# A change to a kernel

A Trainium2 kernel in Tile. Each change is traced through the code before it is run; then its result is given, and at the end why.

## The inputs

From the reference program:

~~~python
D_MODEL = 2048
BATCH = 1
SEQ = 256
DEPTH = 1
CHUNK = 64
SWA_Q_HEADS = 16
SWA_KV_HEADS = 4
SWA_HEAD_DIM = 64
SWA_GROUP = SWA_Q_HEADS // SWA_KV_HEADS
WINDOW = 128
WINDOW_CHUNKS = WINDOW // CHUNK
BAND = (WINDOW_CHUNKS + 1) * CHUNK
SWA_Q_W = SWA_Q_HEADS * SWA_HEAD_DIM
SWA_KV_W = SWA_KV_HEADS * SWA_HEAD_DIM
GDN_HEADS = 8
GDN_HEAD_DIM = 128
GDN_W = GDN_HEADS * GDN_HEAD_DIM
CONV_WIDTH = 4
IN_SIZES = (SWA_Q_W, SWA_KV_W, SWA_KV_W, GDN_W, GDN_W, GDN_W, GDN_W,
            GDN_HEADS, GDN_HEADS, D_MODEL, D_MODEL)
IN_WIDTH = sum(IN_SIZES)
N_GROUPS = 4
EXPERTS_PER_GROUP = 8
N_EXPERTS = N_GROUPS * EXPERTS_PER_GROUP
TOP_K = 2
EXPERT_FF = 512
DEEPNORM_ALPHA = (2 * DEPTH) ** 0.25
DEEPNORM_BETA = (8 * DEPTH) ** -0.25
LN_EPS = 1e-5
RMS_EPS = 1e-6
NEG_INF = -1e30
kernel_name = 'hybrid_swa_gdn_hier_moe_deepnorm_adaln'
_first_inputs = setup_inputs
_narrow_inputs = setup_inputs
~~~

The reference program's inputs, by name, type and shape:

~~~text
x: float32 [1, 256, 2048]
c: float32 [1, 2048]
w_ada: float32 [1, 2048, 12288]
b_ada: float32 [1, 12288]
w_in: float32 [1, 2048, 9744]
conv_w: float32 [1, 4, 3072]
swa_sinks: float32 [1, 16]
gdn_a_log: float32 [1, 8]
gdn_dt_bias: float32 [1, 8]
gdn_norm_w: float32 [1, 128]
w_proj_a: float32 [1, 1024, 2048]
w_proj_b: float32 [1, 1024, 2048]
w_out: float32 [1, 2048, 2048]
ln1_g: float32 [1, 2048]
ln1_b: float32 [1, 2048]
w_router_group: float32 [1, 2048, 4]
b_router_group: float32 [1, 4]
w_router_expert: float32 [1, 2048, 32]
b_router_expert: float32 [1, 32]
w_gate_up: float32 [1, 32, 2048, 1024]
w_down: float32 [1, 32, 512, 2048]
ln2_g: float32 [1, 2048]
ln2_b: float32 [1, 2048]
~~~

## The kernel

This version passes the check below. Parts that the changes do not touch are left out, as marked.

~~~python
import math
from contextlib import ExitStack
import concourse.bass as bass
import concourse.tile as tile
from concourse import mybir
from concourse.bass import ds
from concourse._compat import with_exitstack
F32 = mybir.dt.float32
F32R = mybir.dt.float32r
AF = mybir.ActivationFunctionType
ALU = mybir.AluOpType
AX = mybir.AxisListType
PSUM = bass.MemoryType.PSUM
P = 128
D = 2048
KT = D // P
S = 256
NT = S // P
CH = 64
HQ = 16
GH = 8
HG = 4
NE = 32
EPG = 8
NGRP = 4
FF = 512
CAP = 64
ALPHA = 2.0 ** 0.25
LN_EPS = 1e-5
RMS_EPS = 1e-6
NW1 = 4
LATE = 6
NW2 = 7
PER = (1.5, 1.5, 1.3, 0.7)
ADA = (0.3, 1.0, 1.0, 0.8, 0.6, 0.3)
_C = {}
# ... lines 37 to 41 left out
CW = _o
_S = {}
# ... lines 44 to 48 left out
SW = _o
@with_exitstack
def tile_block(ctx: ExitStack, tc: tile.TileContext, A: dict, out: bass.AP, dbg=None, upto=99):
    nc = tc.nc
    V, SC, G, T = nc.vector, nc.scalar, nc.gpsimd, nc.tensor
    MUL, ADD, SUB = ALU.mult, ALU.add, ALU.subtract
    cp = ctx.enter_context(tc.tile_pool(name="cp", bufs=1))
    wp = ctx.enter_context(tc.tile_pool(name="wp", bufs=4))
    def wload(src):
        w = wp.tile([P, 2048], F32, tag="w", name="w")
        nc.sync.dma_start(w, src)
        return w
    def dump(name, ap):
        if dbg is not None:
            dbg(name, ap)
    cst = cp.tile([P, CW], F32, name="cst")
    sml = cp.tile([P, SW], F32, name="sml")
    rows = cp.tile([20, 512], F32, name="rows")
    nc.scalar.dma_start(sml, A["small"])
    nc.scalar.dma_start(cst, A["cst"])
    nc.scalar.dma_start(rows[0:4, :], A["b24"][4:8, :])
    nc.scalar.dma_start(rows[4:20, :], A["lnr"])
    def C(n):
        o, w = _C[n]
        return cst[:, o:o + w]
    def SM(n):
        o, w = _S[n]
        return sml[:, o:o + w]
    ident, ones = C("ident"), C("ones")
    epsl = cp.tile([P, 1], F32, name="epsl")
    epsr = cp.tile([P, 1], F32, name="epsr")
    G.memset(epsl, LN_EPS)
    G.memset(epsr, RMS_EPS)
    def ln_stats(src, nm):
        st = cp.tile([P, 4, 6], F32, tag="st", name=f"st{nm}", bufs=2)
        for j in range(4):
            V.bn_stats(st[:, j, :], src[:, j * 512:(j + 1) * 512])
        mv = cp.tile([P, 2], F32, tag="mv", name=f"mv{nm}", bufs=4)
        V.bn_aggr(mv, st)
        rs = cp.tile([P, 1], F32, tag="rs", name=f"rs{nm}", bufs=4)
        SC.activation(rs, mv[:, 1:2], AF.Sqrt, bias=epsl)
        V.reciprocal(rs, rs)
        return mv[:, 0:1], rs
    def ln_affine(dst, src, mu, rs, g, b, cols):
        V.scalar_tensor_tensor(dst[:, cols], src[:, cols], mu, g[:, cols], op0=SUB, op1=MUL)
        V.scalar_tensor_tensor(dst[:, cols], dst[:, cols], rs, b[:, cols], op0=MUL, op1=ADD)
    csil = cp.tile([P, KT], F32, name="csil")
    SC.activation(csil, SM("c"), AF.Silu)
    crep = cp.tile([P, KT, 32], F32, name="crep")
    V.tensor_copy(crep, csil.unsqueeze(2).to_broadcast([P, KT, 32]))
    sh2c = cp.tile([P, KT], F32, name="sh2c")
    sc2c = cp.tile([P, KT], F32, name="sc2c")
    R = "right"
    pre = ExitStack()
    up = ExitStack()
    ps_w = pre.enter_context(tc.tile_pool(name="ps_w", bufs=2, space=PSUM))
    ps_a = pre.enter_context(tc.tile_pool(name="ps_a", bufs=1, space=PSUM))
    ps_g = pre.enter_context(tc.tile_pool(name="ps_g", bufs=5, space=PSUM))
    r1 = pre.enter_context(tc.tile_pool(name="r1", bufs=1, side=R))
    gd = up.enter_context(tc.tile_pool(name="gd", bufs=1, side=R))
    r2 = up.enter_context(tc.tile_pool(name="r2", bufs=1, side=R))
    def pg(nm):
        return ps_g.tile([P, 512], F32, tag="g", name=nm)
    def spread(p, src, q):
        n = src.shape[0]
        T.matmul(p, ident[:n, q:q + 1].to_broadcast([n, p.shape[0]]), src, start=True, stop=True)
    def ada_first():
        pa = ps_a.tile([P, 512], F32, tag="ada", name="ada1")
# ... lines 117 to 121 left out
        for j in range(4):
            T.matmul(pa[32 * j:32 * j + 32, :], ident[:20, j:j + 1].to_broadcast([20, 32]), rows,
                     start=False, stop=True)
        mr = cp.tile([P, 512], F32, tag="mr", name="mr1")
        SC.copy(mr, pa)
        mod_cols(mr, sc1c, 1.0)
    mrs = {}
    def ada_steps(which):
        for i in which:
            acc = r1.tile([P, D], F32, tag="acc", name=f"acc{i}")
# ... lines 132 to 139 left out
            pa = ps_a.tile([P, 512], F32, tag="ada", name=f"ada{i}")
            late = range(KT - LATE, KT) if i == 5 else ()
            for j in range(4):
                T.matmul(pa[32 * j:32 * j + 32, :], ones[:, :32], acc[:, 512 * j:512 * j + 512],
                         start=True, stop=not late)
            for k in late:
                yield
# ... lines 147 to 150 left out
            mr = cp.tile([P, 512], F32, tag="mr2" if i == 2 else "mr", name=f"mr{i}")
            SC.copy(mr, pa)
            mrs[i] = mr
            if i in (0, 3, 4):
                mod_cols(mr, {0: sh1c, 3: sh2c, 4: sc2c}[i], float(i == 4))
            yield
    ada = ada_steps((2, 3, 4, 5))
    def mod_cols(mr, dst, add1):
        p = pg("mc")
        for m in range(4):
            T.transpose(p[:, m * P:(m + 1) * P], mr[:, m * P:(m + 1) * P], ident)
        src = p.rearrange("p (m j r) -> p j m r", m=4, j=4)[:, :, :, 0]
        V.tensor_scalar(dst.rearrange("p (j m) -> p j m", j=4), src, 1.0, float(add1), op0=MUL, op1=ADD)
    uh = r2.tile([P, KT, S], F32R, name="uh")
    ul = r2.tile([P, KT, S], F32R, name="ul")
    sh1c = cp.tile([P, KT], F32, name="sh1c")
    sc1c = cp.tile([P, KT], F32, name="sc1c")
    xT = r1.tile([P, KT, S], F32, tag="M0", name="xT")
    for t in range(NT):
        x0 = wp.tile([P, D], F32, tag="w", name=f"x0{t}")
        nc.sync.dma_start(x0, A["x"][t * P:(t + 1) * P, :])
        mu, rs = ln_stats(x0, f"a{t}")
        V.tensor_scalar(x0, x0, mu, rs, op0=SUB, op1=MUL)
        for kq in range(4):
            p = pg(f"xt{t}{kq}")
            for k in range(4):
                T.transpose(p[:, k * P:(k + 1) * P], x0[:, (4 * kq + k) * P:(4 * kq + k + 1) * P], ident)
            SC.copy(xT[:, 4 * kq:4 * kq + 4, t * P:(t + 1) * P], p.rearrange("p (k s) -> p k s", k=4))
    def fold(add):
        for k in range(KT):
            if add:
# ... lines 182 to 184 left out
                else:
                    V.tensor_scalar(xT[:, k, :], xT[:, k, :], sc1c[:, k:k + 1], sh1c[:, k:k + 1], op0=MUL, op1=ADD)
                SC.copy(uh[:, k, :], xT[:, k, :])
                V.tensor_tensor(ul[:, k, :], xT[:, k, :], uh[:, k, :].bitcast(F32), op=SUB)
            else:
# ... lines 190 to 194 left out
    def split(w, n=1024):
        h = r1.tile([P, n], F32R, tag="wh", name="wh", bufs=3)
        lo = r1.tile([P, n], F32R, tag="wl", name="wl", bufs=2)
        SC.copy(h, w)
        V.tensor_tensor(lo, w, h.bitcast(F32), op=SUB)
        return h, lo
    def mm3(p, a, b, first, last):
        T.matmul(p, a[0], b[0], start=first, stop=False)
        T.matmul(p, a[0], b[1], start=False, stop=False)
        T.matmul(p, a[1], b[0], start=False, stop=last)
    jobs, held = [], {}
    def pieces(todo):
        for m, use in todo:
            st = {}
            def prep(hf, m=m, st=st):
                if hf == 0:
                    st["w"] = wload(A["w_in"][m])
                return split(st["w"][:, hf * 1024:(hf + 1) * 1024])
            def fin(sp, hf, m=m, st=st, use=use):
                h, lo = sp
                if hf == 0:
                    st["p"] = ps_w.tile([P, 512], F32, tag="ws", name=f"ws{m}")
                p = st["p"]
                for k in range(8):
                    kk = slice(k * P, (k + 1) * P)
                    K = 8 * hf + k
                    mm3(p[:, :S], (h[:, kk], lo[:, kk]), (uh[:, K, :], ul[:, K, :]), K == 0, K == KT - 1)
                    if k % 2 and k < 7:
                        yield
                if hf:
                    use(p[:, :S])
            for hf in range(2):
                jobs.append((lambda hf=hf, prep=prep: prep(hf), lambda sp, hf=hf, fin=fin: fin(sp, hf)))
    def run(chain=None, per=1.0, adas=0.0, steps=None, drain=True, split_at=None):
        c = a = 0.0
# ... lines 230 to 233 left out
        for i, (_, fin) in enumerate(todo):
            cur, held["n"] = held["n"], (jobs[i + 1][0]() if i + 1 < len(jobs) else None)
            sub = fin(cur)
            for _ in range(4):
                c += per / 4
                while chain is not None and c >= 1.0:
                    c -= next(chain, None) or 1.0
                a += adas / 4
                while a >= 1.0:
                    next(steps if steps is not None else ada, None)
                    a -= 1.0
                next(sub, None)
            for _ in sub:
                pass
        del jobs[:len(todo)]
        if drain and chain is not None:
            for _ in chain:
                pass
    def hilo(h, lo, src):
        SC.copy(h, src)
        V.tensor_tensor(lo, src, h.bitcast(F32), op=SUB)
    beta = gd.tile([P, NT, GH], F32, name="beta")
    cum = gd.tile([P, NT, GH], F32, name="cum")
    ecum = gd.tile([P, NT, GH], F32, name="ecum")
    kdw = gd.tile([P, NT, GH], F32, name="kdw")
    dec = gd.tile([P, 2 * NT, GH], F32, name="dec")
    def gates():
        gg = gd.tile([P, NT, GH], F32, name="gg")
        baT = gd.tile([16, S], F32, name="baT")
# ... lines 263 to 275 left out
        e1 = gd.tile([P, NT, GH], F32, name="e1")
        d1 = gd.tile([P, NT, GH], F32, name="d1")
        l1 = gd.tile([P, NT, GH], F32, name="l1")
        zz = gd.tile([P, NT, GH], F32, name="zz")
        ea = gd.tile([P, GH], F32, name="ea")
# ... lines 281 to 315 left out
    U = NT * HG
    g0s = [None, None]
    o_t = [None, None]
    def conv_todo(gi):
        g0s[gi] = r2.tile([P, 16, S], F32, tag=f"X{2 - gi}", name=f"G0{gi}")
        def use(m, ps):
            mi = 12 * gi + m
            y = g0s[gi][:, m, :]
            SC.activation(y, ps, AF.Copy, scale=conv[:, mi, 3:4])
            for sft in (1, 2, 3):
                V.scalar_tensor_tensor(y[:, sft:], ps[:, :S - sft], conv[:, mi, 3 - sft:4 - sft], y[:, sft:],
                                       op0=MUL, op1=ADD)
            if m % 4 == 3:
                SC.activation(g0s[gi][:, m - 3:m + 1, :], g0s[gi][:, m - 3:m + 1, :], AF.Silu)
        return [(20 + 12 * gi + m, lambda ps, m=m: use(m, ps)) for m in range(12)]
    def gdn(gi):
        h0 = gi * HG
# ... lines 333 to 335 left out
        g1 = r1.tile([P, 1024 + 7 * 512], F32, tag="G1", name=f"G1{gi}")
        vt = g1[:, 0:1024].rearrange("p (t h d) -> p t h d", t=NT, h=HG)
        b5 = [g1[:, 1024 + 512 * j:1536 + 512 * j] for j in range(7)]
        def u3(ap):
            return ap.rearrange("p (u i) -> p u i", u=U)
        def ub(ap):
            return ap.unsqueeze(1).to_broadcast([P, U, 64])
        nn = gd.tile([P, 2, NT, HG], F32, tag="nn", name=f"nn{gi}")
        rn = gd.tile([P, 2, NT, HG], F32, tag="rn", name=f"rn{gi}", bufs=2)
        scr = gd.tile([P, P], F32, tag="scr", name=f"scr{gi}")
        for t in range(NT):
# ... lines 347 to 354 left out
            yield
        SC.activation(nn, nn, AF.Sqrt, bias=epsr)
        V.reciprocal(rn, nn)
        wj = gd.tile([P, NT, HG], F32, tag="wj", name=f"wj{gi}")
        wk = gd.tile([P, NT, HG], F32, tag="wk", name=f"wk{gi}")
# ... lines 360 to 370 left out
        cg = gd.tile([P, NT, HG], F32, tag="cg", name=f"cg{gi}")
# ... lines 372 to 376 left out
        pr = pg(f"pr{gi}")
# ... lines 378 to 381 left out
        V.tensor_tensor(u3(dg), u3(pr), cgu, op=SUB)
# ... lines 383 to 402 left out
        lev = C("lev").rearrange("p (l i) -> p l i", l=6)
        def each(dst, L, Rr):
            for u in range(U):
                for c in range(2):
                    r = slice(64 * c, 64 * c + 64)
                    T.matmul(u3(dst)[r, u, :], u3(L)[r, u, :], Rr(u)[r, :], start=True, stop=True)
        for l in range(6):
            py = pg(f"py{gi}{l}")
            each(py, BT, (lambda u: C("id64")) if l == 0 else (lambda u: u3(Tm)[:, u, :]))
            V.tensor_tensor(u3(Y), u3(py), ub(lev[:, l, :]), op=MUL)
            yield
            prr = pg(f"prr{gi}{l}")
            each(prr, Y, (lambda u: C("id64")) if l == 0 else (lambda u: u3(Rm)[:, u, :]))
            if l == 0:
                G.tensor_tensor(u3(Tm), ub(C("id64")), u3(Y), op=SUB)
                V.tensor_tensor(u3(Rm), ub(C("id64")), u3(prr), op=SUB)
            else:
                if l < 5:
                    pt = pg(f"ptt{gi}{l}")
                    each(pt, Rm, lambda u: u3(Y)[:, u, :])
                    V.tensor_tensor(Tm, Tm, pt, op=SUB)
                V.tensor_tensor(Rm, Rm, prr, op=SUB)
            yield
        f = lambda ap: ap.rearrange("p (h d) -> p h d", h=HG)
        X, Vn, St = f(b5[0]), f(b5[1]), f(b5[5])
        o = gd.tile([P, NT, HG, P], F32, tag="o", name=f"o{gi}", bufs=2)
        o_t[gi] = o
        for ci in range(2 * NT):
# ... lines 431 to 449 left out
            for h in range(HG):
                T.matmul(p2_[r, h, :], u3(Rm)[r, t * HG + h, :], xs[:, h, :], start=True, stop=True)
            SC.copy(Vn[r], p2_[r])
            yield
            if ci < 2 * NT - 1:
# ... lines 455 to 470 left out
        ssq = gd.tile([P, NT, HG], F32, tag="ssq", name=f"ssq{gi}")
        rq = gd.tile([P, NT, HG], F32, tag="rq", name=f"rq{gi}")
# ... lines 473 to 477 left out
        V.tensor_tensor(ssq, ssq, rq, op=MUL)
        SC.activation(ssq, ssq, AF.Sqrt, bias=epsr, scale=1.0 / 128)
        V.reciprocal(ssq, ssq)
        V.tensor_tensor(ssq, ssq, rq, op=MUL)
# ... lines 482 to 484 left out
    at = {}
    oh, ol = [None, None], [None, None]
    def attn_todo():
        def to(i):
            return lambda ps: SC.copy(a0[:, i, :], ps)
        return [(i, to(i)) for i in range(12)]
    def attn_bias():
        shr1 = gd.tile([P, KT, 32], F32, name="shr1")
        V.tensor_copy(shr1, sh1c.unsqueeze(2).to_broadcast([P, KT, 32]))
        bc = gd.tile([P, 4], F32, name="bc")
        for q in (2, 0, 1):
# ... lines 496 to 503 left out
            bs = gd.tile([P, 512], F32, tag="bs", name=f"bs{q}")
            SC.copy(bs, pb)
            pc = pg(f"qc{q}")
            for m in range(4):
# ... lines 508 to 519 left out
    def attn_soft(kv):
# ... lines 521 to 531 left out
        mx = r2.tile([P, NT, 4], F32, tag="mx", name=f"mx{kv}", bufs=2)
# ... lines 533 to 538 left out
        nm = r2.tile([P, NT, 4], F32, tag="nm", name=f"nm{kv}", bufs=2)
        es = r2.tile([P, NT, 4], F32, tag="es", name=f"es{kv}", bufs=2)
# ... lines 541 to 549 left out
        sm_ = r2.tile([P, NT, 4], F32, tag="sm", name=f"sm{kv}", bufs=2)
        yield
        for h in range(4):
            b, hb = h // 2, h % 2
            for r0, t, src, k0, k1 in ((0, 0, s0[:, h, :], 0, 64), (64, 0, s0[:, h, :], 0, 128),
                                       (0, 1, s1[b][:, hb, :], 0, 192), (64, 1, s1[b][:, hb, :], 64, 256)):
                SC.activation(Pt[r0:r0 + 64, h, t * P + k0:t * P + k1], src[r0:r0 + 64, k0:k1], AF.Exp,
                              bias=nm[r0:r0 + 64, t, h:h + 1], scale=64 ** -0.5,
                              accum_out=sm_[r0:r0 + 64, t, h:h + 1])
# ... lines 559 to 565 left out
        at[kv] = Pt
        yield
    def attn_out(g):
        for h in range(4):
            po = pg(f"po{g}{h}")
            for half in range(2):
# ... lines 572 to 575 left out
                PT = r2.tile([P, 384], F32, tag="PT", name=f"PT{kv}{h}", bufs=2)
                (SC.copy if half else V.tensor_copy)(PT, pt[:, :384])
                yield
                o = po[64 * half:64 * half + 64, :]
# ... lines 580 to 583 left out
    def attn():
        at["P"] = r1.tile([P, 3, 1536], F32, tag="G1", name="attP")
        oo = r1.tile([P, 2, 8, S], F32R, tag="M0", name="oA")
        oh[0], ol[0] = oo[:, 0], oo[:, 1]
        for g in range(2):
            yield from attn_soft(2 * g)
            yield from attn_soft(2 * g + 1)
            yield from attn_out(g)
    def seq(*gens):
        for x in gens:
            yield from x
    a0 = r2.tile([P, KT, S], F32, tag="X1", name="a0")
# ... lines 596 to 605 left out
    szT = gd.tile([P, 8, S], F32, name="szT")
    def tz(j):
        def f(ps):
            SC.copy(szT[:, j, :], ps)
            if j == 7:
                SC.activation(szT, szT, AF.Silu)
        return f
# ... lines 613 to 617 left out
    mga = r2.tile([P, KT, S], F32, tag="X2", name="mga")
    mh = ml = None
    def proj_todo(ab, use):
        late = []
        for m in range(KT):
            st = {}
            def sig(ps, m=m, st=st):
                st["g"] = gd.tile([P, S], F32, tag="gt", name=f"gt{ab}_{m}", bufs=3)
                SC.activation(st["g"], ps, AF.Sigmoid)
            def prep(m=m):
                if m % 2 == 0:
                    wpj[0] = wload(A["w_pab"][8 * ab + m // 2])
                return split(wpj[0][:, (m % 2) * 1024:(m % 2 + 1) * 1024])
            def fin(sp, m=m, st=st):
                h, lo = sp
                p = ps_w.tile([P, 512], F32, tag="ws", name=f"pp{ab}{m}")
                for k in range(8):
                    kk = slice(k * P, (k + 1) * P)
                    mm3(p[:, :S], (h[:, kk], lo[:, kk]), (oh[ab][:, k, :], ol[ab][:, k, :]), k == 0, k == 7)
                    if k % 2 and k < 7:
                        yield
                use(m, p[:, :S], st["g"])
# ... lines 640 to 644 left out
    def use_a(m, p, gt):
        V.tensor_tensor(mga[:, m, :], p, gt, op=MUL)
    def use_b(m, p, gt):
        V.tensor_tensor(gt, p, gt, op=MUL)
        V.tensor_tensor(gt, mga[:, m, :], gt, op=ADD)
        hilo(mh[:, m, :], ml[:, m, :], gt)
    proj_todo(0, use_a)
    run(gdn(1), PER[3], ADA[3])
    def out_b():
        oo = r2.tile([P, 2, 8, S], F32R, tag="X1", name="oB")
        oh[1], ol[1] = oo[:, 0], oo[:, 1]
        for j in range(8):
            p = pg(f"ot{j}")
            for t in range(NT):
                T.transpose(p[:, t * P:(t + 1) * P], o_t[j // HG][:, t, j % HG, :], ident)
            V.scalar_tensor_tensor(szT[:, j, :], p[:, :S], SM("nw"), szT[:, j, :], op0=MUL, op1=MUL)
            hilo(oh[1][:, j, :], ol[1][:, j, :], szT[:, j, :])
            yield
    mh = r1.tile([P, KT, S], F32R, tag="M0", name="mh")
    ml = r1.tile([P, KT, S], F32R, tag="G1", name="ml")
# ... lines 665 to 667 left out
    mo = ctx.enter_context(tc.tile_pool(name="mo", bufs=1, reuse_waits="tile"))
    x = [mo.tile([P, D], F32, name=f"x{t}") for t in range(NT)]
    for t in range(NT):
        nc.sync.dma_start(x[t], A["x"][t * P:(t + 1) * P, :])
    wm1 = ctx.enter_context(tc.tile_pool(name="wm1", bufs=NW1, reuse_waits="tile"))
    rwx = ExitStack()
    rw = rwx.enter_context(tc.tile_pool(name="rw", bufs=1, side=R, reuse_waits="tile"))
    ahead = []
    def load_ahead():
        n = len(ahead)
        w = wm1.tile([P, 2048], F32, tag="w1", name="w1")
        nc.sync.dma_start(w, A["w_gu"][(n % 2) * 8 + n // 2])
        ahead.append(w)
    def out_todo():
        for c in range(4):
            ps = []
            for q in range(4):
                st = {}
                def prep(hf, c=c, q=q, st=st):
                    if hf == 0:
                        st["w"] = wload(A["w_out"][4 * c + q])
                        if q == 3 and c in (0, 1):
                            load_ahead()
                    return split(st["w"][:, hf * 1024:(hf + 1) * 1024])
                def fin(sp, hf, c=c, q=q, ps=ps):
# ... lines 693 to 695 left out
                    for k2 in range(2):
                        k = 4 * q + 2 * hf + k2
                        kk = slice(k2 * 512, (k2 + 1) * 512)
                        for t in range(NT):
                            ts_ = slice(t * P, (t + 1) * P)
                            mm3(ps[t], (mh[:, k, ts_], ml[:, k, ts_]), (h[:, kk], lo[:, kk]), k == 0, k == KT - 1)
                            if 2 * k2 + t < 3:
                                yield
                    if q == 3 and hf == 1:
                        evac(c, ps)
                for hf in range(2):
                    jobs.append((lambda hf=hf, prep=prep: prep(hf), lambda sp, hf=hf, fin=fin: fin(sp, hf)))
    sb = mo.tile([P, NT, 4, 6], F32, name="sb")
    sx = mo.tile([P, NT, 4, 6], F32, name="sx")
    g2b = mo.tile([P, D], F32, name="g2b")
    xh = [mo.tile([P, D], F32, name=f"xh{t}") for t in range(NT)]
    L = mo.tile([P, NT, 36], F32, name="L")
    br = rw.tile([P, 36], F32, name="br")
    ncs = rw.tile([P, 36], F32, name="ncs")
    ws = rw.tile([P, KT, 36], F32, name="ws")
    gc = [rw.tile([P, 512], F32, tag="gc", name=f"gc{c}", bufs=2) for c in range(4)]
    l1 = []
    def g1_row(c):
        p = ps_w.tile([P, 512], F32, tag="ws", name=f"g1{c}")
        spread(p, mrs[2], 32 * c)
        SC.copy(gc[c], p)
    def router_prep():
        wr = SM("wr").rearrange("p (k c) -> p k c", k=KT)
        mod2 = rw.tile([P, KT, 2], F32, name="mod2")
# ... lines 725 to 727 left out
        pb = ps_w.tile([P, 512], F32, tag="ws", name="pbr")
        for k in range(KT):
            T.matmul(pb[:36, 0:2], wr[:, k, :], mod2[:, k, :], start=(k == 0), stop=(k == KT - 1))
        rc = rw.tile([36, 2], F32, name="rcol")
        V.tensor_copy(rc, pb[:36, 0:2])
        pb = ps_w.tile([P, 512], F32, tag="ws", name="pbr2")
# ... lines 734 to 738 left out
    def g2_rows():
        for c in range(4):
            p = ps_w.tile([P, 512], F32, tag="ws", name=f"g2{c}")
            spread(p, mrs[5], 32 * c)
            SC.copy(g2b[:, c * 512:(c + 1) * 512], p)
    def evac(c, ps):
        cs = slice(c * 512, (c + 1) * 512)
        for t in range(NT):
            mt = rw.tile([P, 512], F32, tag="mt", name=f"mt{c}{t}", bufs=2)
# ... lines 748 to 752 left out
        if c == 0:
            for q in (0, 4):
                w = wm1.tile([P, D], F32, tag="w1", name=f"l1{q}")
                nc.sync.dma_start(w, A["lnr"][q:q + 4, :].rearrange("a b -> (a b)").partition_broadcast(P))
                l1.append(w)
        if c == 1:
            while 4 not in mrs:
                next(ada)
            router_prep()
# ... lines 762 to 764 left out
    def both(sv, nm):
        mv = mo.tile([P, NT, 2], F32, name=f"mv{nm}")
        for t in range(NT):
            V.bn_aggr(mv[:, t, :], sv[:, t])
        rs = mo.tile([P, NT, 1], F32, name=f"rs{nm}")
        SC.activation(rs, mv[:, :, 1:2], AF.Sqrt, bias=epsl)
        V.reciprocal(rs, rs)
        return mv, rs
    mv, rs = both(sb, "b")
    pl = ps_w.tile([P, 512], F32, tag="ws", name="pl")
    for c in range(4):
        cs = slice(c * 512, (c + 1) * 512)
        uq = rw.tile([P, 4, S], F32, tag="uq", name=f"uq{c}", bufs=2)
        for t in range(NT):
# ... lines 779 to 782 left out
            for k in range(4):
                T.transpose(p[:, k * P:(k + 1) * P], x[t][:, (4 * c + k) * P:(4 * c + k + 1) * P], ident)
            SC.copy(uq[:, :, t * P:(t + 1) * P], p.rearrange("p (k s) -> p k s", k=4))
        for _ in range(2):
            next(ada, None)
        for k in range(4):
            K = 4 * c + k
            T.matmul(pl[:36, :S], ws[:, K, :], uq[:, k, :], start=(K == 0), stop=(K == KT - 1))
    lt = rw.tile([36, S], F32, name="lt")
    SC.copy(lt, pl[:36, :S])
    pl = ps_w.tile([P, 512], F32, tag="ws", name="plt")
    for t in range(NT):
# ... lines 795 to 801 left out
    nmr = mo.tile([P, NT, 1], F32, name="nmr")
    V.scalar_tensor_tensor(nmr, mv[:, :, 0:1], -1.0, rs, op0=MUL, op1=MUL)
    for t in range(NT):
        SC.activation(xh[t], x[t], AF.Identity, bias=nmr[:, t], scale=rs[:, t])
    for _ in ada:
        pass
    g2_rows()
    rwx.close()
    pre.close()
    dump("L", L.rearrange("p t c -> p (t c)"))
    ps_gu = ctx.enter_context(tc.tile_pool(name="ps_gu", bufs=2, space=PSUM, reuse_waits="tile"))
    ps_d = ctx.enter_context(tc.tile_pool(name="ps_d", bufs=2, space=PSUM, reuse_waits="tile"))
    ps_m = ctx.enter_context(tc.tile_pool(name="ps_m", bufs=2, space=PSUM, reuse_waits="tile"))
    def pm(nm):
        return ps_m.tile([P, 512], F32, tag="m", name=nm)
    mo = ctx.enter_context(tc.tile_pool(name="moe", bufs=1, reuse_waits="tile"))
    def sm_tile(n, nm):
        return mo.tile([P, NT, n], F32, name=nm)
    def b3(ap, n):
        return ap.to_broadcast([P, NT, n])
    def tied_max(src, n, dn, nm):
        mxv = sm_tile(1, f"mv_{nm}")
        V.tensor_reduce(mxv[:, :, 0], src, axis=AX.X, op=ALU.max)
        q = sm_tile(n, f"q_{nm}")
        V.tensor_tensor(q, src, b3(mxv, n), op=ALU.is_equal)
        V.tensor_tensor(q, q, C(dn).unsqueeze(1).to_broadcast([P, NT, n]), op=MUL)
        qm = sm_tile(1, f"qm_{nm}")
        V.tensor_reduce(qm[:, :, 0], q, axis=AX.X, op=ALU.max)
        V.tensor_tensor(q, q, b3(qm, n), op=ALU.is_equal)
        return mxv, q
    def b4(og_):
        return og_.unsqueeze(3).to_broadcast([P, NT, NGRP, 8])
    def by_group(ap):
        return ap.rearrange("p t (g e) -> p t g e", g=NGRP)
    gl = L[:, :, 0:4]
    mg, og = tied_max(gl, 4, "d4", "g")
    tg = sm_tile(NE, "tg")
    for t in range(NT):
        V.tensor_tensor(tg[:, t, :].rearrange("p (g e) -> p g e", g=NGRP),
                        L[:, t, 4:36].rearrange("p (g e) -> p g e", g=NGRP),
                        og[:, t, :].unsqueeze(2).to_broadcast([P, NGRP, 8]), op=MUL)
    el = sm_tile(8, "el")
    V.tensor_reduce(el, tg.rearrange("p t (g e) -> p t e g", g=NGRP), axis=AX.X, op=ADD)
    m1, o1 = tied_max(el, 8, "d8", "1")
    el2 = sm_tile(8, "el2")
    V.scalar_tensor_tensor(el2, o1, -1e30, el, op0=MUL, op1=ADD)
    m2, o2 = tied_max(el2, 8, "d8", "2")
    msk8 = sm_tile(8, "msk8")
    V.tensor_add(msk8, o1, o2)
    msk = sm_tile(NE, "msk")
    comb = sm_tile(NE, "comb")
    def over_groups(dst, src):
        for t in range(NT):
            V.tensor_tensor(dst[:, t, :].rearrange("p (g e) -> p g e", g=NGRP),
                            src[:, t, :].unsqueeze(1).to_broadcast([P, NGRP, 8]),
                            og[:, t, :].unsqueeze(2).to_broadcast([P, NGRP, 8]), op=MUL)
    over_groups(msk, msk8)
    pos = sm_tile(NE, "pos")
    for t in range(NT):
        p = pm(f"rk{t}")
        T.matmul(p[:, :NE], C("lt"), msk[:, t, :], start=True, stop=(t == 0))
        if t:
            T.matmul(p[:, :NE], ones, msk[:, 0, :], start=False, stop=True)
        V.scalar_tensor_tensor(pos[:, t, :], msk[:, t, :], -4096.0, p[:, :NE], op0=MUL, op1=ADD)
    eg = sm_tile(4, "eg")
    sg = sm_tile(1, "sg")
    e2 = sm_tile(1, "e2")
    V.tensor_tensor(eg, gl, b3(mg, 4), op=SUB)
    V.tensor_tensor(e2, m2, m1, op=SUB)
    SC.activation(eg, eg, AF.Exp)
    SC.activation(e2, e2, AF.Exp)
    def weights():
        V.tensor_reduce(sg[:, :, 0], eg, axis=AX.X, op=ADD)
        V.scalar_tensor_tensor(sg, e2, 1.0, sg, op0=ADD, op1=MUL)
        V.reciprocal(sg, sg)
        V.tensor_tensor(e2, e2, sg, op=MUL)
        V.tensor_tensor(o1, o1, b3(sg, 8), op=MUL)
        V.tensor_tensor(o2, o2, b3(e2, 8), op=MUL)
        V.tensor_add(o1, o1, o2)
        over_groups(comb, o1)
    cnt = mo.tile([P, NE], F32, name="cnt")
    cmax = mo.tile([P, 1], mybir.dt.int32, name="cmax")
    cmaxf = mo.tile([P, 1], F32, name="cmaxf")
    def counts():
        p = pm("cnt")
        for t in range(NT):
            T.matmul(p[:, :NE], ones, msk[:, t, :], start=(t == 0), stop=(t == NT - 1))
        V.tensor_copy(cnt, p[:, :NE])
        V.tensor_reduce(cmaxf, cnt, axis=AX.X, op=ALU.max)
        V.tensor_copy(cmax, cmaxf)
    def slots(pr, pos2):
        Gs = []
        for t in range(NT):
            Gt = mo.tile([P, 2, CAP], F32, tag=f"G{t}", name=f"G{pr}_{t}")
            V.tensor_tensor(Gt, pos2[:, t, :].unsqueeze(2).to_broadcast([P, 2, CAP]),
                            C("iom").unsqueeze(1).to_broadcast([P, 2, CAP]), op=ALU.is_equal)
            Gs.append(Gt)
        return Gs
    def back(pr, Gs, comb2):
        GT = mo.tile([P, NT, P], F32, tag="GT", name=f"GT{pr}", bufs=2)
        p = pm(f"gt{pr}")
        for t in range(NT):
            Gw = mo.tile([P, 2, CAP], F32, tag=f"Gw{t}", name=f"Gw{pr}_{t}")
            V.tensor_tensor(Gw, Gs[t], comb2[:, t, :].unsqueeze(2).to_broadcast([P, 2, CAP]), op=MUL)
            T.transpose(p[:, t * P:(t + 1) * P], Gw.rearrange("p e s -> p (e s)"), ident)
        V.tensor_copy(GT, p[:, :S].rearrange("p (t s) -> p t s", t=NT))
        return GT
    def gather(pr, Gs):
        XT = mo.tile([P, KT, P], F32, tag="XT", name=f"XT{pr}")
        for kq in range(4):
            p = pm(f"xg{pr}_{kq}")
            for k in range(4):
                for t in range(NT):
                    T.matmul(p[:, k * P:(k + 1) * P], xh[t][:, (4 * kq + k) * P:(4 * kq + k + 1) * P],
                             Gs[t].rearrange("p e s -> p (e s)"), start=(t == 0), stop=(t == NT - 1))
            for k in range(4):
                K = 4 * kq + k
                SC.activation(XT[:, K, :], p[:, k * P:(k + 1) * P], AF.Identity, bias=sh2c[:, K:K + 1],
                              scale=sc2c[:, K:K + 1])
        return XT
    def gate_up(pr, XT, load):
        pgt = ps_gu.tile([P, 512], F32, tag="g", name=f"pg{pr}")
        pup = ps_gu.tile([P, 512], F32, tag="u", name=f"pu{pr}")
        for kk in range(8):
            we = [load(e, kk) for e in range(2)]
            for k2 in range(2):
                k = 2 * kk + k2
                for hv, dst in ((0, pgt), (1, pup)):
                    for e in range(2):
                        T.matmul(dst[64 * e:64 * e + 64, :], XT[:, k, 64 * e:64 * e + 64],
                                 we[e][:, k2 * 1024 + hv * 512:k2 * 1024 + hv * 512 + 512],
                                 start=(k == 0), stop=(k == KT - 1))
        hs = mo.tile([P, FF], F32, tag="hs", name=f"hs{pr}")
        SC.activation(hs, pgt, AF.Silu)
        V.tensor_tensor(hs, hs, pup, op=MUL)
        return hs
    def down(pr, hs, GT, load):
        p = pm(f"ht{pr}")
        for f in range(4):
            T.transpose(p[:, f * P:(f + 1) * P], hs[:, f * P:(f + 1) * P], ident)
        hT = mo.tile([P, 4, P], F32, tag="hT", name=f"hT{pr}")
        V.tensor_copy(hT, p.rearrange("p (f s) -> p f s", f=4))
        for c in range(4):
            cs = slice(c * 512, (c + 1) * 512)
            we = [load(e, c) for e in range(2)]
            pd = ps_d.tile([P, 512], F32, tag="d", name=f"pd{pr}_{c}")
            for f in range(4):
                for e in range(2):
                    T.matmul(pd[64 * e:64 * e + 64, :], hT[:, f, 64 * e:64 * e + 64],
                             we[e][:, f * 512:(f + 1) * 512], start=(f == 0), stop=(f == 3))
            dn = mo.tile([P, 512], F32, tag="dn", name=f"dn{pr}_{c}", bufs=2)
            V.tensor_tensor(dn, pd, g2b[:, cs], op=MUL)
            for t in range(NT):
                p = pm(f"cb{pr}_{c}{t}")
                T.matmul(p, GT[:, t, :], dn, start=True, stop=True)
                V.tensor_tensor(x[t][:, cs], x[t][:, cs], p, op=ADD)
    wm = ctx.enter_context(tc.tile_pool(name="wm", bufs=NW2, side=R, reuse_waits="tile"))
    nld = [0]
    rings = [1] * 2 + [None] * NW2 + [wload] * 4 + [1] * 2
    def wload2(src):
        j = nld[0] % len(rings)
        nld[0] += 1
        if rings[j] is wload:
            return wload(src)
        if rings[j]:
            w = wm1.tile([P, 2048], F32, tag="w1", name="w1")
        else:
            w = wm.tile([P, 2048], F32, tag="w2", name="w2")
        nc.sync.dma_start(w, src)
        return w
    def gu_load(pr, e, kk):
        if pr == 0 and 2 * kk + e < len(ahead):
            return ahead[2 * kk + e]
        return wload2(A["w_gu"][(2 * pr + e) * 8 + kk])
    def pair(pr):
        return pos[:, :, 2 * pr:2 * pr + 2], comb[:, :, 2 * pr:2 * pr + 2]
    def overflow():
        NU = 3 * (NE // 2)
        ov = mo
        rp = ov.tile([P, NT, 3 * NE], F32, name="ov_pos")
        rc = ov.tile([P, NT, 3 * NE], F32, name="ov_comb")
        need = ov.tile([P, NU], F32, name="ov_need")
        pc = ov.tile([P, NE // 2], F32, name="ov_pc")
        V.tensor_reduce(pc, cnt.rearrange("p (a b) -> p a b", b=2), axis=AX.X, op=ALU.max)
        for r in range(3):
            V.tensor_scalar(rp[:, :, NE * r:NE * (r + 1)], pos, float(CAP * (r + 1)), None, op0=ALU.subtract)
            V.tensor_copy(rc[:, :, NE * r:NE * (r + 1)], comb)
            V.tensor_scalar(need[:, 16 * r:16 * r + 16], pc, float(CAP * (r + 1)), None, op0=ALU.is_gt)
        pf = [ov.tile([P, NU], F32, name=f"ov_pf{j}") for j in range(2)]
        V.tensor_copy(pf[0], need)
        for j in range(6):
            d = 1 << j
            a, b = pf[j % 2], pf[(j + 1) % 2]
            V.tensor_copy(b[:, :d], a[:, :d])
            V.tensor_tensor(b[:, d:], a[:, d:], a[:, :NU - d], op=ALU.add)
        incl, eq = pf[0], pf[1]
        nn = ov.tile([P, 1], mybir.dt.int32, name="ov_n")
        V.tensor_copy(nn, incl[:, NU - 1:NU])
        V.tensor_tensor(incl, incl, need, op=ALU.subtract)
        pid = C("pid")
        V.tensor_scalar(eq, incl, pid, None, op0=ALU.is_equal)
        V.tensor_tensor(eq, eq, need, op=ALU.mult)
        V.tensor_tensor(eq, eq, C("iota")[:, :NU], op=ALU.mult)
        col = ov.tile([P, 32], F32, name="ov_col")
        V.tensor_reduce(col[:, 0:1], eq, axis=AX.X, op=ALU.add)
        V.tensor_copy(col[:, 1:32], col[:, 0:1].to_broadcast([P, 31]))
        p = pm("ov_row")
        T.matmul(p[:32, :P], col, ident, start=True, stop=True)
        lu = ov.tile([32, P], F32, name="ov_lu")
        lp = ov.tile([32, P], F32, name="ov_lp")
        lui = ov.tile([32, P], mybir.dt.int32, name="ov_lui")
        lpi = ov.tile([32, P], mybir.dt.int32, name="ov_lpi")
        V.tensor_copy(lu, p[:32, :P])
        V.tensor_scalar(lp, lu, 16.0, -16.0, op0=ALU.is_ge, op1=ALU.mult)
        V.tensor_add(lp, lp, lu)
        V.tensor_scalar(lu, lp, 16.0, -16.0, op0=ALU.is_ge, op1=ALU.mult)
        V.tensor_add(lp, lp, lu)
        V.tensor_copy(lui, p[:32, :P])
        V.tensor_copy(lpi, lp)
        n = nc.values_load(nn[0:1, 0:1], min_val=0, max_val=NU)
        with tc.For_i(0, n, 1) as i:
            u = nc.values_load(lui[0:1, ds(i, 1)], engines=[mybir.EngineType.DVE], min_val=0, max_val=NU - 1)
            q = nc.values_load(lpi[0:1, ds(i, 1)], engines=[mybir.EngineType.SP], min_val=0, max_val=NE // 2 - 1)
            p2_ = ov.tile([P, NT, 2], F32, name="ov_p2")
            c2_ = ov.tile([P, NT, 2], F32, name="ov_c2")
            V.tensor_copy(p2_, rp[:, :, ds(u * 2, 2)])
            V.tensor_copy(c2_, rc[:, :, ds(u * 2, 2)])
            Gs = slots("ov", p2_)
            XT = gather("ov", Gs)
            GT = back("ov", Gs, c2_)
            hs = gate_up("ov", XT, lambda e, kk: wload2(
                A["w_gu"][ds(q * 16 + (e * 8 + kk), 1)].rearrange("o p f -> (o p) f")))
            down("ov", hs, GT, lambda e, f: wload2(
                A["w_dn"][ds(q * 8 + (e * 4 + f), 1)].rearrange("o p f -> (o p) f")))
    NP = NE // 2
    OVP = 8
    nxt = None
    for pr in range(NP):
        if pr == OVP:
            mxc = nc.values_load(cmax[0:1, 0:1], min_val=0, max_val=S)
            with tc.If(mxc > CAP):
                overflow()
        if nxt is None:
            Gs = slots(pr, pair(pr)[0])
            XT = gather(pr, Gs)
            if pr == 0:
                weights()
                counts()
                for t in range(NT):
                    SC.activation(x[t], x[t], AF.Copy, scale=ALPHA)
            GT = back(pr, Gs, pair(pr)[1])
        else:
            XT, GT = nxt
        hs = gate_up(pr, XT, lambda e, kk: gu_load(pr, e, kk))
        nxt = None
        if pr + 1 not in (OVP, NP):
            Gs = slots(pr + 1, pair(pr + 1)[0])
            XT1 = gather(pr + 1, Gs)
            nxt = (XT1, back(pr + 1, Gs, pair(pr + 1)[1]))
        down(pr, hs, GT, lambda e, f: wload2(A["w_dn"][(2 * pr + e) * 4 + f]))
    l2g, l2b = [wp.tile([P, D], F32, tag="w", name=f"l2{n}") for n in "gb"]
    for dst, q in ((l2g, 12), (l2b, 16)):
        for c in range(4):
            p = pm(f"l2{q + c}")
            spread(p, rows, q + c)
            SC.copy(dst[:, c * 512:(c + 1) * 512], p)
    st = [ln_stats(x[t], f"d{t}") for t in range(NT)]
    nb = cp.tile([P, 1], F32, name="nb")
    V.tensor_tensor(nb, st[1][0], st[1][1], op=MUL)
    V.tensor_scalar(nb, nb, -1.0, None, op0=MUL)
    for t, hf in ((1, 0), (0, 0), (0, 1), (1, 1)):
        hc = slice(hf * 1024, (hf + 1) * 1024)
        if (t, hf) == (1, 0):
            SC.activation(x[t][:, hc], x[t][:, hc], AF.Identity, bias=nb, scale=st[t][1])
            G.tensor_tensor(x[t][:, hc], x[t][:, hc], l2g[:, hc], op=MUL)
            G.tensor_tensor(x[t][:, hc], x[t][:, hc], l2b[:, hc], op=ADD)
        else:
            ln_affine(x[t], x[t], *st[t], l2g, l2b, hc)
        nc.sync.dma_start(out[t * P:(t + 1) * P, hc], x[t][:, hc])
def _consts():
    import numpy as np
    a = np.zeros((P, CW), np.float32)
    def put(n, v):
        o, w = _C[n]
        a[:v.shape[0], o:o + w] = v
    j = np.arange(P)[:, None]
    i = np.arange(P)[None, :]
    same = (j // CH) == (i // CH)
    put("ident", j == i)
    put("cum", same & (j <= i))
    put("sell", same & (j % CH == CH - 1))
    put("selc", np.concatenate([np.broadcast_to(j == CH - 1, (P, P)), np.broadcast_to(j == 2 * CH - 1, (P, P))], 1))
    put("lt", j < i)
    put("ones", np.ones((P, P)))
    jj = j % CH
    ii = np.arange(CH)[None, :]
    put("strict", jj < ii)
    put("incl", jj <= ii)
    put("id64", jj == ii)
    lev = []
    for l in range(6):
        s = 1 << l
        lev.append((jj // (2 * s) == ii // (2 * s)) & ((jj // s) % 2 == 1) & ((ii // s) % 2 == 0))
    put("lev", np.concatenate(lev, 1))
    put("iota", np.broadcast_to(np.arange(CAP)[None, :], (P, CAP)))
    put("iom", np.broadcast_to(np.arange(CAP)[None, :] - 4096.0, (P, CAP)))
    put("d4", np.broadcast_to(4.0 - np.arange(4)[None, :], (P, 4)))
    put("d8", np.broadcast_to(8.0 - np.arange(8)[None, :], (P, 8)))
    put("pid", j)
    return a
def pack(inp):
    import numpy as np
    g = {k: np.asarray(v) for k, v in inp.items()}
    r = {"cst": _consts()}
    r["x"] = g["x"].reshape(S, D)
    r["w_ada"] = g["w_ada"].reshape(D, 6 * D)
    r["b24"] = g["b_ada"].reshape(24, 512)
    order = []
    for gg in range(2):
        for i in range(4):
            order += [8 * gg + i, 8 * gg + 4 + i]
    hperm = np.concatenate([np.arange(h * 64, h * 64 + 64) for h in order])
    cols = [hperm, np.arange(1024, 1536), np.arange(4608, 5632)]
    cperm = []
    for gi in range(2):
        for part in range(3):
            cperm.append(np.arange(part * 1024 + gi * 512, part * 1024 + gi * 512 + 512))
    cperm = np.concatenate(cperm)
    cols += [1536 + cperm, np.arange(5648, 9744)]
    cols = np.concatenate(cols)
    w = g["w_in"].reshape(D, -1)
    r["w_in"] = w[:, cols].reshape(KT, P, 76, P).transpose(2, 1, 0, 3).reshape(76, P, D)
    sm = np.zeros((P, SW), np.float32)
    def put(n, v):
        o, wd = _S[n]
        sm[:, o:o + wd] = v
    put("c", g["c"].reshape(KT, P).T)
    put("conv", g["conv_w"].reshape(4, -1)[:, cperm].reshape(4, 24, P).transpose(2, 1, 0).reshape(P, 96))
    put("sink", np.broadcast_to(g["swa_sinks"].reshape(1, 16), (P, 16)))
    put("alog", np.broadcast_to(g["gdn_a_log"].reshape(1, 8), (P, 8)))
    put("dt", np.broadcast_to(g["gdn_dt_bias"].reshape(1, 8), (P, 8)))
    put("nw", g["gdn_norm_w"].reshape(P, 1))
    br = np.concatenate([g["b_router_group"].reshape(1, 4), g["b_router_expert"].reshape(1, 32)], 1)
    put("br", np.broadcast_to(br, (P, 36)))
    wr = np.concatenate([g["w_router_group"].reshape(D, 4), g["w_router_expert"].reshape(D, 32)], 1)
    put("wr", wr.reshape(KT, P, 36).transpose(1, 0, 2).reshape(P, -1))
    put("wba", w[:, 5632:5648].reshape(KT, P, 16).transpose(1, 0, 2).reshape(P, -1))
    r["small"] = sm
    pab = []
    for n, perm in (("w_proj_a", hperm), ("w_proj_b", np.arange(1024))):
# ... lines 1152 to 1155 left out
    r["lnr"] = np.concatenate([g[n].reshape(4, 512) for n in ("ln1_g", "ln1_b", "ln2_g", "ln2_b")], 0)
    r["w_gu"] = g["w_gate_up"].reshape(NE, 8, 2, P, 2 * FF).transpose(0, 1, 3, 2, 4).reshape(NE * 8, P, D)
    r["w_dn"] = g["w_down"].reshape(NE, 4, P, 4, 512).transpose(0, 3, 2, 1, 4).reshape(NE * 4, P, D)
    return {k: np.ascontiguousarray(v) for k, v in r.items()}
def kernel(**inputs):
# ... lines 1161 to 1166 left out
    aps = {k: nc.dram_tensor(f"in_{k}", v.shape, _mybir.dt.from_np(v.dtype), kind="ExternalInput").ap()
           for k, v in arrays.items()}
    o = nc.dram_tensor("out_0", (S, D), F32, kind="ExternalOutput").ap()
    with _tile.TileContext(nc) as tc:
        tile_block(tc, aps, o)
    r = _run(nc, [{f"in_{k}": v for k, v in arrays.items()}], core_ids=[0])
    return r.results[0]["out_0"].reshape(1, S, D)
~~~

## The check

Each version is built for the chip and then run in the instruction-level simulator with its race detector on. The run must end, and the outputs must be finite and agree with the reference within bounds. A version can fail by a data race, a semaphore race, a deadlock, NaN or inf, wrong values, a read of memory that it has not written, or a refusal by the build. The simulator fills memory that was never written with NaN and refuses most reads of bytes that still belong to an earlier tile. Tile gives a tile its slot at its first write; tiles of one tag take their slots in the order in which the code first writes them, while other ready work may be reordered; a deadlock over slots is found when the kernel is built.

## Change 1, to the kernel above

~~~diff
--- before.py
+++ after.py
@@ -889,6 +889,7 @@
         V.tensor_copy(cnt, p[:, :NE])
         V.tensor_reduce(cmaxf, cnt, axis=AX.X, op=ALU.max)
         V.tensor_copy(cmax, cmaxf)
+    warm = mo.tile([P, 1], F32, name="warm")
     def slots(pr, pos2):
         Gs = []
         for t in range(NT):
@@ -933,6 +934,8 @@
                                  start=(k == 0), stop=(k == KT - 1))
         hs = mo.tile([P, FF], F32, tag="hs", name=f"hs{pr}")
         SC.activation(hs, pgt, AF.Silu)
+        if pr == NE // 2 - 1:
+            SC.activation(warm, epsl, AF.Sqrt)
         V.tensor_tensor(hs, hs, pup, op=MUL)
         return hs
     def down(pr, hs, GT, load):
@@ -958,6 +961,10 @@
     wm = ctx.enter_context(tc.tile_pool(name="wm", bufs=NW2, side=R, reuse_waits="tile"))
     nld = [0]
     rings = [1] * 2 + [None] * NW2 + [wload] * 4 + [1] * 2
+    def wload_m(src):
+        w = wm.tile([P, 2048], F32, tag="w2", name="w2")
+        nc.sync.dma_start(w, src)
+        return w
     def wload2(src):
         j = nld[0] % len(rings)
         nld[0] += 1
@@ -966,7 +973,7 @@
         if rings[j]:
             w = wm1.tile([P, 2048], F32, tag="w1", name="w1")
         else:
-            w = wm.tile([P, 2048], F32, tag="w2", name="w2")
+            return wload_m(src)
         nc.sync.dma_start(w, src)
         return w
     def gu_load(pr, e, kk):
@@ -1029,18 +1036,21 @@
             Gs = slots("ov", p2_)
             XT = gather("ov", Gs)
             GT = back("ov", Gs, c2_)
-            hs = gate_up("ov", XT, lambda e, kk: wload2(
+            hs = gate_up("ov", XT, lambda e, kk: wload_m(
                 A["w_gu"][ds(q * 16 + (e * 8 + kk), 1)].rearrange("o p f -> (o p) f")))
-            down("ov", hs, GT, lambda e, f: wload2(
+            down("ov", hs, GT, lambda e, f: wload_m(
                 A["w_dn"][ds(q * 8 + (e * 4 + f), 1)].rearrange("o p f -> (o p) f")))
+    def last_rows():
+        l2 = [wp.tile([P, D], F32, tag="w", name=f"l2{n}") for n in "gb"]
+        for dst, q in zip(l2, (12, 16)):
+            for c in range(4):
+                p = pm(f"l2{q + c}")
+                spread(p, rows, q + c)
+                SC.copy(dst[:, c * 512:(c + 1) * 512], p)
+        return l2
     NP = NE // 2
-    OVP = 8
     nxt = None
     for pr in range(NP):
-        if pr == OVP:
-            mxc = nc.values_load(cmax[0:1, 0:1], min_val=0, max_val=S)
-            with tc.If(mxc > CAP):
-                overflow()
         if nxt is None:
             Gs = slots(pr, pair(pr)[0])
             XT = gather(pr, Gs)
@@ -1054,17 +1064,16 @@
             XT, GT = nxt
         hs = gate_up(pr, XT, lambda e, kk: gu_load(pr, e, kk))
         nxt = None
-        if pr + 1 not in (OVP, NP):
+        if pr + 1 < NP:
             Gs = slots(pr + 1, pair(pr + 1)[0])
             XT1 = gather(pr + 1, Gs)
             nxt = (XT1, back(pr + 1, Gs, pair(pr + 1)[1]))
+        if pr == NP - 1:
+            l2g, l2b = last_rows()
         down(pr, hs, GT, lambda e, f: wload2(A["w_dn"][(2 * pr + e) * 4 + f]))
-    l2g, l2b = [wp.tile([P, D], F32, tag="w", name=f"l2{n}") for n in "gb"]
-    for dst, q in ((l2g, 12), (l2b, 16)):
-        for c in range(4):
-            p = pm(f"l2{q + c}")
-            spread(p, rows, q + c)
-            SC.copy(dst[:, c * 512:(c + 1) * 512], p)
+    mxc = nc.values_load(cmax[0:1, 0:1], min_val=0, max_val=S)
+    with tc.If(mxc > CAP):
+        overflow()
     st = [ln_stats(x[t], f"d{t}") for t in range(NT)]
     nb = cp.tile([P, 1], F32, name="nb")
     V.tensor_tensor(nb, st[1][0], st[1][1], op=MUL)
~~~

### Trace

1. The diff, hunk by hunk.
 - `warm = mo.tile([P, 1], F32, name="warm")`: a new tile, own tag, in the pool "moe".
 - `gate_up`: at `pr == NE // 2 - 1` a ScalarE Sqrt from `epsl` to `warm`, after the Silu on `pgt`.
 - `wload_m`: a new helper, always tag "w2" of `wm` (7 slots). `wload2` calls it for a `None` entry.
 - `overflow`: both weight loaders become `wload_m`.
 - `last_rows`: two `wp` tiles, tag "w" (4 slots), filled through eight `ps_m` tiles (2 banks).
 - The `If` block and `OVP` leave the loop. Pair 8 is now prefetched during pair 7.
 - `last_rows()` runs before `down(15)`. The `If` follows the loop and precedes `ln_stats`.

2. The `warm` tile. `mo` was rebound by `mo = ctx.enter_context(tc.tile_pool(name="moe", ...))` before this line, so the tile lives in a pool that stays open to the end. It adds one small slot per partition, which is little growth. The SBUF total cannot be formed, as the offset lines are left out.

3. The added activation. Input `epsl` is `[P, 1]` in SBUF, written by `G.memset(epsl, LN_EPS)` at the start; output `warm` is `[P, 1]` F32 in SBUF. Both are legal for ScalarE, and sqrt of 1e-5 is finite. Nothing reads `warm`. Does the call inside the loop body fire too? There `pr` is `"ov"`, and `"ov" == 15` is false. Neighbours on ScalarE are the Silu that fills `hs` and the copies in `last_rows`. Neither shares bytes with `warm`. Could it leave a wrong activation table for a later Silu in the overflow? The Trainium skill's page on ScalarE activation LUTs says a pass puts a load before every activation that needs one, so this costs time only.

4. The `wload2` edit. For `rings[j] is None` the old path made a "w2" tile and issued `nc.sync.dma_start(w, src)`; the new path does the same inside `wload_m` and returns, so there is no double DMA. For a truthy entry `w` is set and the shared DMA line follows. `rings[j] is wload` still returns earlier.

5. Does `last_rows` starve tag "w"? `l2g` and `l2b` stay live until `ln_affine`, so 2 of 4 slots are pinned from their first write. Any "w" tile after that would share two slots. The loads have to be counted. `len(rings)` = 2 + 7 + 4 + 2 = 15; entries 0–1 are w1, 2–8 w2, 9–12 `wload`, 13–14 w1.
 - Pair 0: `load_ahead()` runs for c = 0 and 1, as printed, so `ahead` holds 2 tiles. `gate_up(0)` makes 14 calls and `down(0)` 8: total 22.
 - Pairs 1 to 14: 14 × 24 = 336, total 358. The overflow trace no longer advances `nld`.
 - `gate_up(15)`: calls 358 to 373. 358 mod 15 = 13, so the entries are 13, 14, 0, 1, 2–8, 9–12, 13. The four "w" tiles are calls 369–372.
 - `down(15)`: calls 374 to 381, entries 14, 0, 1, 2, 3, 4, 5, 6: three w1 and five w2. None is `wload`.
 With `wload_m` in the overflow, no "w" tile is first written after `l2b` at all. Two pinned slots block nobody.

6. Can the first write of `l2g` close a cycle? It needs a "w" slot from calls 369–372, freed by the matmuls of `gate_up(15)`. Those need `XT` of pair 15, made by `gather(15)` before `down(14)`, and the `ps_gu` tiles, freed by pair 14's Silu and multiply. None of these needs anything from `last_rows`. The `ps_m` tiles of `last_rows` come after all of `down(14)`'s in first-write order and before `ht15`. Each is freed by its `SC.copy`. `down(15)` then waits for ScalarE copies that wait on earlier PE work. The chain runs one way.

7. Operands of `spread(p, rows, q + c)`: `rows` is `[20, 512]` and q + c runs 12 to 19, within `ident[:20, q:q + 1]`. Rows 4–19 come from `A["lnr"]` and rows 0–3 from `b24`, loaded at the start. The column is broadcast to `[20, 128]`, the output is one 2 KiB bank, and `start=True` clears it. Entries 12–15 are `ln2_g` and 16–19 are `ln2_b`, so `zip(l2, (12, 16))` pairs them properly.

8. Removed `If` block at pair 8. While `pr == 7`, the code now runs `slots(8)`, `gather(8)` and `back(8)` before `down(7)`. `XT` has one slot, last read by `gate_up(7)`, which precedes. `GT` has `bufs=2`: `GT7` is held until `down(7)` and `GT8` takes the other. `G0`/`G1` of pair 7 were last read by `back(7)`. This is the same sequence as pair 6 to 7. At `pr == 15` the test `16 < 16` is false and `nxt` stays None. No wait is lost: the removed `If` produced only increments to `x`.

9. The last trip binds `l2g, l2b`, since `pr == NP - 1` is always reached. They are defined for the tail.

10. Does the late overflow still read what it needs? It reads `cnt`, `pos` and `comb` (single-name "moe" tiles, no later writer), `xh` and `g2b` (in the first `mo` pool, entered on `ctx`), `sh2c` and `sc2c` (in `cp`). `cmax` is written by `counts()` at pair 0. All are still allocated. It adds into `x[t]` through `V.tensor_tensor(x[t][:, cs], x[t][:, cs], p, op=ADD)`; the ALPHA scale happened at pair 0 and `ln_stats(x[t], ...)` comes after the `If`. Addition is order-independent except for rounding.

11. Slots in the loop body. `XT`, `hs`, `hT`, `dn`, `GT`, `G0`, `G1`, `Gw0` and `Gw1` carry the same tags as before. Pair 15's copies have their last readers in traced code before the `If`, and `nxt` is None, so no prefetched tile crosses it. `wload_m` is called 8 × 2 + 4 × 2 = 24 times per trip over 7 slots. Each `we` pair is consumed before the next pair is needed, so at least 2 slots suffice. Trips 0, 1 and the last repeat the same 24.

12. Registers: `q` is loaded for SP only, and `wload_m` issues on `nc.sync`, which is SP. `u` is loaded for DVE and used by `V.tensor_copy` only. The largest q is 15: `q * 16 + 15` = 255 of 256 rows in `w_gu`, `q * 8 + 7` = 127 of 128 in `w_dn`. In bounds.

13. PSUM accumulation. The `pgt` and `pup` tiles place two experts on partitions 0–63 and 64–127, which are different quadrants of a bank. The Trainium skill's PSUM page says `first_mm` clears only the quadrants written. The new `last_rows` tiles are whole separate banks, so no open group is cut.

14. Weighing. The riskiest new access is the early, long-held claim of two "w" slots by `l2g` and `l2b` before `down(15)`. The ring count in step 5 closes it: calls 374–381 never reach entries 9–12, and `overflow` now loads through `wload_m` only. The moved `If` finds all its inputs live and `x` complete before `ln_stats`. No fault was found, so the forecast is that the version runs and agrees with the reference.

Verdict before the run: it passes the check (chance of passing: 90 in 100).

### Result

The version passed the check.

## Why change 1 passed

A near version deadlocked:

~~~text
DeadlockException: Deadlock detected!
Tile w_13504 (needed by I-13322, BassTileConditionalBlock from kernel.py::1068) is waiting for a slot of tag 'w' (without tag= or offset=, a tile's tag is its name) of pool 'wp' (bufs=4); only 2 of that tag's slots are held (by l2b_13192, l2g_13191), but this control-flow block can't start until as many are free as its body uses.
If the tiles on a line above must be live at the same time, raise bufs= for their tag or give some of them another tag.
  line 1172, in kernel: with _tile.TileContext(nc) as tc:
~~~

From that version to this one:

~~~diff
--- before.py
+++ after.py
@@ -890,4 +890,5 @@
         V.tensor_reduce(cmaxf, cnt, axis=AX.X, op=ALU.max)
         V.tensor_copy(cmax, cmaxf)
+    warm = mo.tile([P, 1], F32, name="warm")
     def slots(pr, pos2):
         Gs = []
@@ -934,4 +935,6 @@
         hs = mo.tile([P, FF], F32, tag="hs", name=f"hs{pr}")
         SC.activation(hs, pgt, AF.Silu)
+        if pr == NE // 2 - 1:
+            SC.activation(warm, epsl, AF.Sqrt)
         V.tensor_tensor(hs, hs, pup, op=MUL)
         return hs
@@ -959,4 +962,8 @@
     nld = [0]
     rings = [1] * 2 + [None] * NW2 + [wload] * 4 + [1] * 2
+    def wload_m(src):
+        w = wm.tile([P, 2048], F32, tag="w2", name="w2")
+        nc.sync.dma_start(w, src)
+        return w
     def wload2(src):
         j = nld[0] % len(rings)
@@ -967,5 +974,5 @@
             w = wm1.tile([P, 2048], F32, tag="w1", name="w1")
         else:
-            w = wm.tile([P, 2048], F32, tag="w2", name="w2")
+            return wload_m(src)
         nc.sync.dma_start(w, src)
         return w
@@ -1030,7 +1037,7 @@
             XT = gather("ov", Gs)
             GT = back("ov", Gs, c2_)
-            hs = gate_up("ov", XT, lambda e, kk: wload2(
+            hs = gate_up("ov", XT, lambda e, kk: wload_m(
                 A["w_gu"][ds(q * 16 + (e * 8 + kk), 1)].rearrange("o p f -> (o p) f")))
-            down("ov", hs, GT, lambda e, f: wload2(
+            down("ov", hs, GT, lambda e, f: wload_m(
                 A["w_dn"][ds(q * 8 + (e * 4 + f), 1)].rearrange("o p f -> (o p) f")))
     def last_rows():
~~~

The easiest place to break is the `If` that now follows `last_rows()`. `l2g` and `l2b` pin two of the four `wp` slots of tag "w", and `ln_affine` reads them only after the block. The version holds because both loaders inside `overflow` are `wload_m`, whose only tile is `wm.tile([P, 2048], F32, tag="w2", name="w2")`, so the body asks for no "w" slot.

In the near version those loaders were `wload2`. After pair 15 the ring has made 22 + 15 × 24 = 382 calls, so it stands at entry 7. The 24 calls traced in the loop body then cross entries 9–12 twice, which is eight "w" tiles through `wload`. The message states the deciding rule: the block "can't start until as many are free as its body uses". It names `l2b_13192` and `l2g_13191` as the holders. They are released only by readers placed behind the block, so the wait never ends.

The "w2" tiles of `down(15)` have their readers before the block, so all seven slots can be free. In the kernel before the change, the `If` stood at `OVP` and the `l2` tiles were first written after the loop.

On a chip. No chip run of this version is shown, and a pass in the simulator leaves that open.

The trace in hindsight. The forecast was right. Step 5 decided it: the pinned pair, and no "w" tile written after `l2b` because `overflow` loads through `wload_m`. Its counts recompute: 358 calls before pair 15, entries 9–12 at calls 369–372, and `down(15)` on entries 14, 0, 1, 2–6. One detail of step 6 is false: `ps_gu` has `bufs=2` per tag, so the `pgt` and `pup` of pair 15 take the slots of pair 13 and wait for pair 13's Silu and multiply, not for pair 14's. The step's conclusion stands, since those readers are earlier still and need nothing from `last_rows`. Step 11 tested "w2" by two slots sufficing for each `we` pair; the message sets a stricter test at a block, slots free for the whole body, and this also holds since every earlier "w2" reader precedes the `If`. The pass settles step 2's open space total, and step 8's removed block as far as the simulator checks it. Whether its inputs entered the overflow is not shown. No step rested on a guess about left-out lines.

To carry over. When tiles are made live across an `If` or a loop, list every tag that the block's body allocates, including through a rotating loader, and check that the slots its body uses can be free before the block starts without any reader that stands behind it.
